# First feed-forward start-up: deferred norm finish and evacuation, private first-weight buffers, and small-tile layout in SBUF

A Trainium2 kernel in Tile, reviewed for correctness before it was run.

## The reference

~~~python
import jax, jax.numpy as jnp
from jax import lax
import numpy as np
D_MODEL = 1024
BATCH = 1
SEQ = 512
DEPTH = 1
CHUNK = 64
Q_BLOCK = 128
D_A = D_MODEL // 2
N_A = 64
H_A = D_A // N_A
LORA_W = max(32, int(round(1.8 * D_A ** 0.5 / 32)) * 32)
LORA_A = max(32, int(round(1.8 * D_A ** 0.5 / 32)) * 32)
LORA_G = max(32, int(round(0.6 * D_A ** 0.8 / 32)) * 32)
LNX_EPS = 64e-5
D_B = D_MODEL // 2
HD_B = 64
H_B = D_B // HD_B
D_FF = ((8 * D_MODEL // 3 + 255) // 256) * 256
RMS_EPS = 1e-6
SHIFT_COLS = 3 * D_A + LORA_W + LORA_A + LORA_G
FOX_COLS = 3 * D_B + H_B
IN_COLS = SHIFT_COLS + FOX_COLS + 2 * D_MODEL
kernel_name = "rwkv7_fox_gated_macaron_block"
def rms_norm(x, g):
    xf = x.astype(jnp.float32)
    y = xf * lax.rsqrt(jnp.mean(xf * xf, axis=-1, keepdims=True) + RMS_EPS)
    return (y * g.astype(jnp.float32)).astype(x.dtype)
def swiglu(h, w1, w3, w2):
    return (jax.nn.silu(h @ w1) * (h @ w3)) @ w2
def token_shift(u, mu):
    prev = jnp.pad(u, ((0, 0), (1, 0), (0, 0)))[:, :-1]
    return u + (prev - u) * mu
def rwkv7_recurrence(r, w, k, v, a, b):
    B, S, H, N = r.shape
    n_chunks = S // CHUNK
    def to_chunks(t):
        return jnp.moveaxis(t, 1, 0).reshape(n_chunks, CHUNK, B, H, N)
    def step(state, inp):
        r_t, w_t, k_t, v_t, a_t, b_t = inp
        sa = jnp.einsum('bhvk,bhk->bhv', state, a_t)
        state = (state * w_t[:, :, None, :]
                 + sa[..., :, None] * b_t[:, :, None, :]
                 + v_t[..., :, None] * k_t[:, :, None, :])
        y_t = jnp.einsum('bhvk,bhk->bhv', state, r_t)
        return state, y_t
    def chunk_step(state, chunk_inp):
        return lax.scan(step, state, chunk_inp)
    xs = tuple(to_chunks(t) for t in (r, w, k, v, a, b))
    state0 = jnp.zeros((B, H, N, N), jnp.float32)
    _, ys = lax.scan(chunk_step, state0, xs)
    return jnp.moveaxis(ys.reshape(S, B, H, N), 0, 1)
def rwkv7_mixer(p, w0, w_up, a0, a_up, g_up, k_k, k_a, r_k, lnx_g, lnx_b):
    B, S, _ = p.shape
    f32 = jnp.float32
    r, k, v, w_lo, a_lo, g_lo = jnp.split(
        p, [D_A, 2 * D_A, 3 * D_A, 3 * D_A + LORA_W, 3 * D_A + LORA_W + LORA_A], axis=-1)
    w_log = -jax.nn.softplus(-(w0 + jnp.tanh(w_lo) @ w_up)) - 0.5
    decay = jnp.exp(-jnp.exp(w_log.astype(f32)))
    a = jax.nn.sigmoid(a0 + a_lo @ a_up)
    g = jax.nn.sigmoid(g_lo) @ g_up
    def heads(t):
        return t.astype(f32).reshape(B, S, H_A, N_A)
    r, k, v, a, decay = heads(r), heads(k), heads(v), heads(a), heads(decay)
    kk = k * k_k.astype(f32).reshape(H_A, N_A)
    kk = kk / jnp.maximum(jnp.sqrt(jnp.sum(kk * kk, axis=-1, keepdims=True)), 1e-12)
    k = k * (1.0 + (a - 1.0) * k_a.astype(f32).reshape(H_A, N_A))
    y = rwkv7_recurrence(r, decay, k, v, -kk, kk * a)
    mu = jnp.mean(y, axis=-1, keepdims=True)
    var = jnp.mean(jnp.square(y - mu), axis=-1, keepdims=True)
    y = ((y - mu) * lax.rsqrt(var + LNX_EPS)).reshape(B, S, D_A)
    y = y * lnx_g.astype(f32) + lnx_b.astype(f32)
    bonus = jnp.sum(r * k * r_k.astype(f32), axis=-1, keepdims=True) * v
    y = (y + bonus.reshape(B, S, D_A)) * g.astype(f32)
    return y.astype(p.dtype)
def forgetting_attention(q, k, v, log_f):
    B, H, S, hd = q.shape
    nb = S // Q_BLOCK
    scale = 1.0 / np.sqrt(hd).astype(np.float32)
    cum = jnp.cumsum(log_f, axis=-1)
    q_blocks = q.reshape(B, H, nb, Q_BLOCK, hd).transpose(2, 0, 1, 3, 4)
    c_blocks = cum.reshape(B, H, nb, Q_BLOCK).transpose(2, 0, 1, 3)
    pos_k = jnp.arange(S)
    def one_block(args):
        i, q_i, c_i = args
        s = jnp.einsum('bhqd,bhkd->bhqk', q_i, k, preferred_element_type=jnp.float32) * scale
        s = s + c_i[..., :, None] - cum[..., None, :]
        pos_q = i * Q_BLOCK + jnp.arange(Q_BLOCK)
        mask = pos_k[None, :] <= pos_q[:, None]
        s = jnp.where(mask, s, -jnp.inf)
        pr = jax.nn.softmax(s, axis=-1)
        return jnp.einsum('bhqk,bhkd->bhqd', pr.astype(v.dtype), v)
    out = lax.map(one_block, (jnp.arange(nb), q_blocks, c_blocks))
    return out.transpose(1, 2, 0, 3, 4).reshape(B, H, S, hd)
def fox_mixer(p, f_bias, q_norm, k_norm):
    B, S, _ = p.shape
    q, k, v, f_lo = jnp.split(p, [D_B, 2 * D_B, 3 * D_B], axis=-1)
    def heads(t):
        return t.reshape(B, S, H_B, HD_B).transpose(0, 2, 1, 3)
    q = rms_norm(heads(q), q_norm)
    k = rms_norm(heads(k), k_norm)
    v = heads(v)
    log_f = jax.nn.log_sigmoid((f_lo + f_bias).astype(jnp.float32)).transpose(0, 2, 1)
    o = forgetting_attention(q, k, v, log_f)
    return o.transpose(0, 2, 1, 3).reshape(B, S, D_B)
def setup_inputs(seed: int = 0) -> dict:
    key = jax.random.key(seed)
    ks = jax.random.split(key, 28)
    L = DEPTH
    f32 = jnp.float32
    def nrm(k, shape, scale):
        return jax.random.normal(k, shape, f32) * scale
    def gain(k, shape):
        return 1.0 + 0.05 * jax.random.normal(k, shape, f32)
    return {
        "x": nrm(ks[0], (BATCH, SEQ, D_MODEL), 1.0),
        "ffn1_norm": gain(ks[1], (L, D_MODEL)),
        "ffn1_w1": nrm(ks[2], (L, D_MODEL, D_FF), D_MODEL ** -0.5),
        "ffn1_w3": nrm(ks[3], (L, D_MODEL, D_FF), D_MODEL ** -0.5),
        "ffn1_w2": nrm(ks[4], (L, D_FF, D_MODEL), D_FF ** -0.5),
        "mix_norm": gain(ks[5], (L, D_MODEL)),
        "w_in": nrm(ks[6], (L, D_MODEL, IN_COLS), D_MODEL ** -0.5),
        "shift_mu": jax.random.uniform(ks[7], (L, SHIFT_COLS), f32),
        "rwkv_w0": jax.random.uniform(ks[8], (L, D_A), f32, -6.5, -1.5),
        "rwkv_w_up": nrm(ks[9], (L, LORA_W, D_A), 0.5 * LORA_W ** -0.5),
        "rwkv_a0": nrm(ks[10], (L, D_A), 0.1),
        "rwkv_a_up": nrm(ks[11], (L, LORA_A, D_A), LORA_A ** -0.5),
        "rwkv_g_up": nrm(ks[12], (L, LORA_G, D_A), LORA_G ** -0.5),
        "rwkv_k_k": 0.85 + 0.05 * jax.random.normal(ks[13], (L, D_A), f32),
        "rwkv_k_a": gain(ks[14], (L, D_A)),
        "rwkv_r_k": nrm(ks[15], (L, H_A, N_A), 0.1),
        "rwkv_lnx_g": gain(ks[16], (L, D_A)),
        "rwkv_lnx_b": nrm(ks[17], (L, D_A), 0.02),
        "rwkv_proj": nrm(ks[18], (L, D_A, D_MODEL), D_A ** -0.5),
        "fox_f_bias": 2.0 + 0.5 * jax.random.normal(ks[19], (L, H_B), f32),
        "fox_q_norm": gain(ks[20], (L, HD_B)),
        "fox_k_norm": gain(ks[21], (L, HD_B)),
        "fox_proj": nrm(ks[22], (L, D_B, D_MODEL), D_B ** -0.5),
        "w_out": nrm(ks[23], (L, D_MODEL, D_MODEL), D_MODEL ** -0.5),
        "ffn2_norm": gain(ks[24], (L, D_MODEL)),
        "ffn2_w1": nrm(ks[25], (L, D_MODEL, D_FF), D_MODEL ** -0.5),
        "ffn2_w3": nrm(ks[26], (L, D_MODEL, D_FF), D_MODEL ** -0.5),
        "ffn2_w2": nrm(ks[27], (L, D_FF, D_MODEL), D_FF ** -0.5),
        "final_norm": gain(jax.random.fold_in(key, 99), (D_MODEL,)),
    }
def reference(x, ffn1_norm, ffn1_w1, ffn1_w3, ffn1_w2, mix_norm, w_in, shift_mu,
              rwkv_w0, rwkv_w_up, rwkv_a0, rwkv_a_up, rwkv_g_up, rwkv_k_k, rwkv_k_a, rwkv_r_k,
              rwkv_lnx_g, rwkv_lnx_b, rwkv_proj, fox_f_bias, fox_q_norm, fox_k_norm, fox_proj,
              w_out, ffn2_norm, ffn2_w1, ffn2_w3, ffn2_w2, final_norm):
    for l in range(DEPTH):
        x = x + 0.5 * swiglu(rms_norm(x, ffn1_norm[l]), ffn1_w1[l], ffn1_w3[l], ffn1_w2[l])
        h = rms_norm(x, mix_norm[l])
        p = h @ w_in[l]
        p_rwkv = token_shift(p[..., :SHIFT_COLS], shift_mu[l])
        p_fox = p[..., SHIFT_COLS:SHIFT_COLS + FOX_COLS]
        gates = jax.nn.sigmoid(p[..., SHIFT_COLS + FOX_COLS:])
        gate_a, gate_b = gates[..., :D_MODEL], gates[..., D_MODEL:]
        y_a = rwkv7_mixer(p_rwkv, rwkv_w0[l], rwkv_w_up[l], rwkv_a0[l], rwkv_a_up[l], rwkv_g_up[l],
                          rwkv_k_k[l], rwkv_k_a[l], rwkv_r_k[l], rwkv_lnx_g[l], rwkv_lnx_b[l]) @ rwkv_proj[l]
        y_b = fox_mixer(p_fox, fox_f_bias[l], fox_q_norm[l], fox_k_norm[l]) @ fox_proj[l]
        x = x + (gate_a * y_a + gate_b * y_b) @ w_out[l]
        x = x + 0.5 * swiglu(rms_norm(x, ffn2_norm[l]), ffn2_w1[l], ffn2_w3[l], ffn2_w2[l])
    return rms_norm(x, final_norm)
_drawn_inputs = setup_inputs
def setup_inputs(seed=0):
    import zlib
    import numpy as np
    out = dict(_drawn_inputs(seed))
    spreads = {}
    factors = {'rwkv_w_up': 8.0,
     'rwkv_a0': 5.371,
     'rwkv_k_k': 4.188,
     'rwkv_k_a': 3.855,
     'rwkv_lnx_g': 4.191,
     'rwkv_lnx_b': 8.0,
     'fox_q_norm': 7.86,
     'fox_k_norm': 8.0,
     'ffn2_norm': 3.047}
    for name, (base, spread) in spreads.items():
        noise = np.random.default_rng([zlib.crc32(name.encode()), seed]).standard_normal(out[name].shape)
        drawn = base * np.exp(spread * noise) if base else spread * noise
        out[name] = __import__('jax').numpy.asarray(drawn.astype(out[name].dtype))
    for name, factor in factors.items():
        out[name] = (out[name] * factor).astype(out[name].dtype)
    return out
~~~

## The kernel before

This version passed the check below.

Parts that the change does not touch are left out, as marked.

~~~python
import math
from contextlib import ExitStack
import concourse.bass as bass
import concourse.tile as tile
from concourse import mybir
from concourse.masks import make_identity
from concourse._compat import with_exitstack
F32 = mybir.dt.float32
F32R = mybir.dt.float32r
BF16 = mybir.dt.bfloat16
AF = mybir.ActivationFunctionType
ALU = mybir.AluOpType
AX = mybir.AxisListType
PSUM = bass.MemoryType.PSUM
DRAM = bass.MemoryType.DRAM
P = 128
T = 512
D = 1024
KD = D // P
DFF = 2816
KF = DFF // P
DA = 512
NP = DA // P
C = 32
NC = T // C
NB = T // P
RMS_EPS = 1e-6
LNX_EPS = 64e-5
DEC = math.exp(-0.5)
PAR_FFN1, PAR_MIX, PAR_FFN2, PAR_MU = 0, 8, 16, 24
PAR_MUA, PAR_MUG = 36, 37
PAR_W0, PAR_A0, PAR_KK, PAR_KA, PAR_RK, PAR_LG, PAR_LB = 38, 42, 46, 50, 54, 58, 62
PAR_Q, PAR_K, PAR_F = 66, 67, 68
PAR_N = 69
COL_W = 3 * DA
COL_G = COL_W + 64
COL_Q = COL_W + 160
COL_KF = COL_Q + 512
COL_VF = COL_KF + 512
COL_F = COL_VF + 512
COL_GA = COL_F + 8
COL_GB = COL_GA + D
# ... lines 43 to 49 left out
):
    nc = tc.nc
    dve, act, pool, pe = nc.vector, nc.scalar, nc.gpsimd, nc.tensor
    cp = ctx.enter_context(tc.tile_pool(name="cp", bufs=1))
    xp = ctx.enter_context(tc.tile_pool(name="xp", bufs=1))
    wp = ctx.enter_context(tc.tile_pool(name="wp", bufs=2))
    tp = ctx.enter_context(tc.tile_pool(name="tp", bufs=4))
    pm = ctx.enter_context(tc.tile_pool(name="pm", bufs=2, space=PSUM))
    pr = ctx.enter_context(tc.tile_pool(name="pr", bufs=3, space=PSUM))
    pf = ctx.enter_context(tc.tile_pool(name="pf", bufs=3, space=PSUM))
    dp = ctx.enter_context(tc.tile_pool(name="dp", bufs=1, space=DRAM))
    def bank(name, pool_=None):
        pool_ = pool_ or pm
        return pool_.tile([P, T], F32, tag="b", name=name)
    def tmp(name, shape=(P, T), dt=F32, tag="t", **kw):
        return tp.tile(list(shape), dt, tag=tag, name=name, **kw)
    ident = cp.tile([P, P], F32, name="ident")
    make_identity(nc, ident)
    identb = cp.tile([P, P], BF16, name="identb")
    dve.tensor_copy(identb[:], ident[:])
    ones = cp.tile([P, P], F32, name="ones")
    dve.memset(ones[:], 1.0)
    onesr = cp.tile([P, P], F32R, name="onesr")
    dve.tensor_copy(onesr[:], ones[:])
    bones = tmp("bones", (P, P))
    dve.memset(bones[:], 0.0)
    dve.memset(bones[0:64, 0:64], 1.0)
    dve.memset(bones[64:128, 64:128], 1.0)
    center = cp.tile([P, P], F32R, name="center")
    dve.scalar_tensor_tensor(center[:], bones[:], -1.0 / 64, ident[:], op0=ALU.mult, op1=ALU.add)
    bonesr = cp.tile([P, P], F32R, name="bonesr")
    dve.tensor_copy(bonesr[:], bones[:])
    epsr = cp.tile([P, 1], F32, name="epsr")
    dve.memset(epsr[:], RMS_EPS)
    epsl = cp.tile([P, 1], F32, name="epsl")
    dve.memset(epsl[:], LNX_EPS)
    onec = cp.tile([P, 1], F32, name="onec")
    gmask = cp.tile([P, 2, C], F32, name="gmask")
    dmask = cp.tile([P, P], BF16, name="dmask")
    sel = cp.tile([P, 8], F32, name="sel")
    def load_raw(aps, kt, n):
        raw = wp.tile([P, kt, n], F32, tag="raw", name="raw", bufs=3)
        for c0, src in aps:
            nc.sync.dma_start(raw[:, :, c0:c0 + src.shape[1]],
                              src.rearrange("(k p) c -> p k c", p=P))
        return raw
    def split_w(raw, kt, n, eng=None, own=None):
        if own is None:
            hi = wp.tile([P, kt, n], F32R, tag="whi", name="whi", bufs=2)
            lo = wp.tile([P, kt, n], F32R, tag="wlo", name="wlo", bufs=2)
        else:
            hi, lo = [xp.tile([P, kt, n], F32R, tag=f"x{i}{own}", name=f"own{i}{own}") for i in "hl"]
        act.copy(hi[:], raw[:])
        (eng or dve).tensor_tensor(lo[:], raw[:], hi[:].bitcast(F32), op=ALU.subtract)
        return hi, lo
    def load_w(aps, kt, n, eng=None, own=None):
        return split_w(load_raw(aps, kt, n), kt, n, eng, own)
    def mm3(ps, whi, wlo, xhi, xlo, first, last):
        pe.matmul(ps, whi, xhi, start=first, stop=False)
        pe.matmul(ps, whi, xlo, start=False, stop=False)
        return pe.matmul(ps, wlo, xhi, start=False, stop=last)
    def ln_act(out, in_, **kw):
        pre = act.preload_act_table_set("natural_log_exp_and_others")
        tc.keep_in_program_order(pre)
        tc.keep_in_program_order(act.activation(out, in_, AF.Ln, **kw))
    def exact(ps, mat, src):
        hi, lo = tmp("shi", dt=F32R), tmp("slo", dt=F32R)
        act.copy(hi[:], src)
        dve.tensor_tensor(lo[:], src, hi[:].bitcast(F32), op=ALU.subtract)
        pe.matmul(ps, mat[:], hi[:], start=True, stop=False)
        pe.matmul(ps, mat[:], lo[:], start=False, stop=True)
    def split(dst_hi, dst_lo, src, hi_eng="act"):
        cast = act.copy(dst_hi, src) if hi_eng == "act" else dve.tensor_copy(dst_hi, src)
        dve.tensor_tensor(dst_lo, src, dst_hi.bitcast(F32), op=ALU.subtract)
        return cast
    xctx = ExitStack()
    rtp = xctx.enter_context(tc.tile_pool(name="xr1", bufs=1, side="right"))
    xT = [rtp.tile([P, T], F32, name=f"xT{c}") for c in range(KD)]
    class Norm:
        def __init__(s, gain):
            s.hi, s.lo, s.gain, s.n = [None] * KD, [None] * KD, gain, 0
            s.acc = None
            s.rstd = None
        def scale(s, c, eng=None):
            g = pc(s.gain + c)
            hi = xp.tile([P, T], F32R, tag=f"xh{c}", name=f"xh{c}")
            lo = xp.tile([P, T], F32R, tag=f"xl{c}", name=f"xl{c}")
            if eng is act:
                act.activation(hi[:], xT[c][:], AF.Copy, scale=g)
            else:
                dve.tensor_scalar(hi[:], xT[c][:], g, None, op0=ALU.mult)
            dve.scalar_tensor_tensor(lo[:], xT[c][:], g, hi[:].bitcast(F32),
                                     op0=ALU.mult, op1=ALU.subtract)
            s.hi[c], s.lo[c] = hi, lo
        def square(s, c, eng=None):
            if s.n == 0:
                s.acc = xp.tile([P, T], F32, tag="acc", name="acc", bufs=2)
                act.activation(s.acc[:], xT[c][:], AF.Square)
            else:
                sq = tmp("sq")
                act.activation(sq[:], xT[c][:], AF.Square)
                if s.n < KD - 1:
                    s.tail = (eng or pool).tensor_tensor(s.acc[:], s.acc[:], sq[:], op=ALU.add)
                else:
                    s.last = sq
            s.n += 1
        def add(s, c):
            s.scale(c)
            s.square(c)
        def finish(s):
            ps = bank("ssum", pr)
            dve.tensor_tensor(s.acc[:], s.acc[:], s.last[:], op=ALU.add)
            exact(ps[:], onesr, s.acc[:])
            ln = tmp("rln")
            ln_act(ln[:], ps[:], bias=epsr[:, 0:1], scale=1.0 / D)
            s.rstd = xp.tile([P, T], F32, tag="rstd", name="rstd")
            act.activation(s.rstd[:], ln[:], AF.Exp, scale=-0.5)
        def cols(s, ps, whi, wlo, m, holes=()):
            mms = []
            for k in range(KD):
                with tc.issue_after(holes.pop(0).ins) if holes else ExitStack():
                    mms.append(mm3(ps, whi[:, k, 0:m], wlo[:, k, 0:m], s.hi[k][:], s.lo[k][:], k == 0, k == KD - 1))
            return mms
    par = cp.tile([P, PAR_N], F32, name="par")
    def pc(i):
        return par[:, i:i + 1]
    g1 = rtp.tile([8, P], F32, name="g1")
    nc.scalar.dma_start(g1[:], ffn1_norm[0].rearrange("(a b) -> a b", b=P))
    warm = bank("warm", pf)
    for _ in range(8):
        pe.matmul(warm[:, 0:P], ones[:], ones[:], start=True, stop=True)
    gtp = bank("gtp", pr)
    pe.transpose(gtp[:, 0:8], g1[:], ident[0:8, 0:8])
    dve.tensor_copy(par[:, 0:8], gtp[:, 0:8])
    nrm = Norm(PAR_FFN1)
    with tc.tile_pool(name="x0", bufs=1) as x0:
        xin = [x0.tile([P, NB, D // 4], F32, name=f"xin{g}") for g in range(4)]
        first = []
        for g in range(4):
            nc.sync.dma_start(xin[g][:], x[0, :, g * 256:(g + 1) * 256].rearrange("(b p) c -> p b c", p=P))
            for w, at in ((ffn1_w1, 0), (ffn1_w3, 1)):
                if g == at:
                    first.append(load_raw([(0, w[0][:, 0:P])], KD, P))
        for c in range(KD):
            ps = bank("xtp", pr)
            for b in range(NB):
                pe.transpose(ps[:, b * P:(b + 1) * P], xin[c // 2][:, b, (c % 2) * P:(c % 2 + 1) * P], ident[:])
            cx = act.copy(xT[c][:], ps[:])
            nrm.scale(c, act if (85 >> c) & 1 else dve)
            for i, at in enumerate((0, 2)):
                if c == at:
                    first[i] = (bank(f"f{i}"), split_w(first[i], KD, P, (dve, pool)[i]))
            for i, at in enumerate((0, 2)):
                for k in range(KD):
                    if c == max(k, at) if k <= at else c == k:
                        ps, (wh, wl) = first[i]
                        mm3(ps[:], wh[:, k, :], wl[:, k, :], nrm.hi[k][:], nrm.lo[k][:], k == 0, k == KD - 1)
        with tc.issue_after(cx.ins):
            for c in range(KD):
                nrm.square(c, pool if c < 3 else dve)
    pin = pool.memset(onec[:], 1.0)
    tc.keep_in_program_order(pin)
    rows = rtp.tile([PAR_N, P], F32, name="rows")
    loraw = rtp.tile([P, DA], F32, name="loraw")
    uw, ux = [rtp.tile([96, DA], F32R, name=n) for n in ("uw", "ux")]
    q0, q1, q2 = slice(0, 32), slice(32, 64), slice(64, 96)
    def f32(ap):
        return ap.bitcast(F32)
    pool.memset(rows[:], 0.0)
    def masks():
# ... lines 220 to 251 left out
    def place_params():
        ptp = bank("ptp")
        pe.transpose(ptp[:, 0:PAR_N], rows[:], ident[0:PAR_N, 0:PAR_N])
        dve.tensor_copy(par[:, 8:PAR_N], ptp[:, 8:PAR_N])
        dve.tensor_scalar(par[:, PAR_Q:PAR_Q + 1], par[:, PAR_Q:PAR_Q + 1], 0.125, None, op0=ALU.mult)
        pool.tensor_copy(uw[q0], loraw[q0, :])
        pool.tensor_copy(uw[q1], loraw[q0, :])
        pool.tensor_tensor(uw[q2], loraw[q0, :], f32(uw[q0]), op=ALU.subtract)
        pool.tensor_copy(ux[q0], loraw[q1, :])
        pool.tensor_copy(ux[q2], loraw[q1, :])
        pool.tensor_copy(ux[q1], loraw[q1, :])
        pool.tensor_tensor(ux[q1], loraw[q1, :], f32(ux[q1]), op=ALU.subtract)
    def ffn(nrm, w1, w3, w2, nxt, during=(), first=None, final=None):
        with tc.tile_pool(name="hp", bufs=1) as hp:
            hh, hl = [], []
            for j in range(KF):
                c0 = j * P
                if j == 0 and first:
                    pa, pb = [f[0] for f in first]
                else:
                    pa = bank("pa")
                    pb = bank("pb", pr)
                    for ps, w in ((pa, w1), (pb, w3)):
                        nrm.cols(ps[:], *load_w([(0, w[0][:, c0:c0 + P])], KD, P), P)
                if j == 0:
                    nrm.finish()
                if j in during:
                    with tc.issue_after(pin.ins):
                        during[j]()
                a = tmp("fa")
                dve.tensor_tensor(a[:], pa[:], nrm.rstd[:], op=ALU.mult)
                sa = tmp("fs")
                act.activation(sa[:], a[:], AF.Silu)
                b = tmp("fb")
                dve.tensor_tensor(b[:], pb[:], nrm.rstd[:], op=ALU.mult)
                h = tmp("fh")
                dve.tensor_tensor(h[:], b[:], sa[:], op=ALU.mult)
                hi = hp.tile([P, T], F32R, name=f"hh{j}")
                lo = hp.tile([P, T], F32R, name=f"hl{j}")
                split(hi[:], lo[:], h[:], "dve")
                hh.append(hi)
                hl.append(lo)
            cuts = ((0, 8), (8, 8), (16, 6))
            for m in range(KD - (final is not None)):
                ps = bank("pd")
                for k0, kn in cuts:
                    wh, wl = load_w([(0, w2[0][k0 * P:(k0 + kn) * P, m * P:(m + 1) * P])], kn, P)
                    for k in range(k0, k0 + kn):
                        mm3(ps[:], wh[:, k - k0, :], wl[:, k - k0, :], hh[k][:], hl[k][:], k == 0, k == KF - 1)
                dve.scalar_tensor_tensor(xT[m][:], ps[:], 0.5, xT[m][:], op0=ALU.mult, op1=ALU.add)
                nxt(m)
            if final is not None:
                m = KD - 1
                quarters = [(k0, min(4, KF - k0)) for k0 in range(0, KF, 4)]
                ws = [load_w([(0, w2[0][k0 * P:(k0 + kn) * P, m * P:(m + 1) * P])], kn, P, own=i)
                      for i, (k0, kn) in enumerate(quarters)]
                for h in range(2):
                    ps = bank("pd")
                    cols = slice(h * T // 2, (h + 1) * T // 2)
                    for (k0, kn), (wh, wl) in zip(quarters, ws):
                        for k in range(k0, k0 + kn):
                            mm3(ps[:, 0:T // 2], wh[:, k - k0, :], wl[:, k - k0, :], hh[k][:, cols], hl[k][:, cols],
                                k == 0, k == KF - 1)
                    dve.scalar_tensor_tensor(xT[m][:, cols], ps[:, 0:T // 2], 0.5, xT[m][:, cols],
                                             op0=ALU.mult, op1=ALU.add)
                    final(h)
    mix = Norm(PAR_MIX)
    xsave = dp.tile([KD, P, T], F32, name="xsave")
    def mix_add(c):
        nc.gpsimd.dma_start(xsave[c], xT[c][:])
        mix.add(c)
    ffn(nrm, ffn1_w1, ffn1_w3, ffn1_w2, mix_add, {2: load_params, 4: masks, 10: place_params}, first)
    W = w_in[0]
    def win(c0, n=P):
        return [(0, W[:, c0:c0 + n])]
    nrm2 = Norm(PAR_FFN2)
    with ExitStack() as mx:
        rp = mx.enter_context(tc.tile_pool(name="rp", bufs=1))
        holes = []
        sctx = ExitStack()
        sp = sctx.enter_context(tc.tile_pool(name="sp", bufs=1))
        G = [[sp.tile([P, NC, 2, C], F32, name=f"G{p}{q}", tag=f"G{p}{q}") for q in range(2)] for p in range(NP)]
        BKs = [sp.tile([P, NC, 2, C], F32, name=f"BK{p}", tag=f"BK{p}") for p in range(NP)]
        def duo(tag, name, dt=F32):
            return sp.tile([P, 2, T], dt, name=name, tag=tag)
        codes = duo("RD0", "codes", F32R)
        Ls = duo("RD1", "Ls")
        spare = [h[:, i] for h in (duo("RD2", "spare0"), duo("RD3", "spare1")) for i in range(2)]
        Tall = sp.tile([P, 2 * C * C], F32, name="Tall", tag="Tall")
        nka = rp.tile([P, NP], F32, name="nka")
        dve.tensor_scalar(nka[:], par[:, PAR_KA:PAR_KA + NP], -1.0, None, op0=ALU.mult)
        tiny = rp.tile([P, 2], F32, name="tiny")
        dve.memset(tiny[:, 0:1], 1e-24)
        dve.memset(tiny[:, 1:2], -1e-24)
        omu = rp.tile([P, PAR_W0 - PAR_MU], F32, name="omu")
        dve.tensor_scalar(omu[:], par[:, PAR_MU:PAR_W0], -1.0, 1.0, op0=ALU.mult, op1=ALU.add)
        def shifted(o, src, rows, mu):
            act.activation(o[0:rows, :], src[0:rows, :], AF.Copy, scale=omu[0:rows, mu - PAR_MU:mu - PAR_MU + 1])
            dve.scalar_tensor_tensor(o[0:rows, 1:T], src[0:rows, 0:T - 1], pc(mu)[0:rows, :], o[0:rows, 1:T],
                                     op0=ALU.mult, op1=ALU.add)
        mix.finish()
        tc.keep_in_program_order(act.preload_act_table_set("sigmoid_and_others"))
        psa, psg = bank("pl"), bank("pl")
        mix.cols(psa[0:72, :], *load_w([(0, W[:, COL_W:COL_W + 64]), (64, W[:, COL_F:COL_F + 8])], KD, 72), 72)
        mix.cols(psg[0:96, :], *load_w(win(COL_G, 96), KD, 96), 96)
        rc = rp.tile([P, NB], F32, name="rc")
        rps = bank("rct", pr)
        for b in range(NB):
            pe.transpose(rps[:, b * P:(b + 1) * P], mix.rstd[:, b * P:(b + 1) * P], ident[:])
        dve.tensor_copy(rc[:], rps[:, 0:T:P])
        la = rp.tile([P, T], F32, name="la", tag="la")
        lg = tmp("lg")
        lgsave = dp.tile([96, T], F32, name="lgsave")
        fz = la
        def normed(ps, rows=P):
            u = tmp("u")
            dve.tensor_tensor(u[0:rows, :], ps[0:rows, :], mix.rstd[0:rows, :], op=ALU.mult)
            return u
        u = normed(psa, 72)
        shifted(la, u, 64, PAR_MUA)
        dve.tensor_scalar(fz[64:72, :], u[64:72, :], pc(PAR_F)[64:72, :], None, op0=ALU.add)
        u = normed(psg, 96)
        shifted(lg, u, 96, PAR_MUG)
# ... lines 375 to 387 left out
        for p in range(NP):
            za.append((zslots[2 * p], zslots[2 * p + 1]))
            for i, (w_, x_, par0, o) in enumerate(((uw, lw, PAR_W0, zslots[2 * p]), (ux, lx, PAR_A0, zslots[2 * p + 1]))):
                ps = bank("pz", (pr, pf)[i])
                pe.matmul(ps[:], w_[0:96, p * P:(p + 1) * P], x_[0:96, :], start=True, stop=True)
                tc.keep_in_program_order(act.activation(o, ps[:], AF.Sigmoid, bias=pc(par0 + p)))
        logs = tc.keep_in_program_order(act.preload_act_table_set("natural_log_exp_and_others"))
        xctx.close()
        fctx = ExitStack()
        vtp = fctx.enter_context(tc.tile_pool(name="vtp", bufs=1, side="right"))
        pctx = ExitStack()
        t2 = pctx.enter_context(tc.tile_pool(name="t2", bufs=1, side="right"))
        cmask = t2.tile([P, T], F32, name="cmask")
        pool.memset(cmask[:], 1.0)
        pool.memset(cmask[:].rearrange("p (c t) -> p c t", t=C)[:, :, 0:1], 0.0)
        PC = rp.tile([P, NP, NC], F32, name="PC")
        Ld = dp.tile([P, C, C], F32, name="Ld")
        Td = dp.tile([P, C, C], F32, name="Td")
        V4 = rp.tile([P, NP, T], F32, name="V4", tag="V4")
        vs = [V4[:, p] for p in range(NP)]
        bsave = dp.tile([NP, P, T], F32, name="bsave")
        ch = lambda t: t[:].rearrange("p (c t) -> p c t", t=C)
        alt = {"Pi": Tall[:, 0:T], "kk": Tall[:, T:2 * T], "Pp": Tall[:, 2 * T:2 * T + NC * (C + 1)]}
        def prep(name, p, n=T):
            if p % 2 == 0:
                return alt[name]
            t = t2.tile([P, n], F32, name=name, tag=name)
            return t[:]
        def work(name, dt=F32):
            late = name in ("kka", "rk", "bon")
            return t2.tile([P, T], dt, name=name, tag="sb" if late else "sa", bufs=3 if late else 5)
        def column(c0, p, o, mu):
            ps = bank("pk")
            mms = mix.cols(ps[:], *load_w(win(c0 + p * P), KD, P), P)
            u = t2.tile([P, T], F32, name="u", tag="u", bufs=3)
            dve.tensor_tensor(u[:], ps[:], mix.rstd[:], op=ALU.mult)
            shifted(o, u, P, PAR_MU + mu + p)
            return mms
        gsave = dp.tile([2 * KD, P, T], F32, name="gsave")
        def plain_gate(m):
            ps = bank("pgt")
            mms = mix.cols(ps[:], *load_w(win(COL_GA + m * P), KD, P), P)
            g = xp.tile([P, T], F32, tag="acc", name="gs", bufs=2)
            if m < NP:
                dve.tensor_tensor(g[:], ps[:], mix.rstd[:], op=ALU.mult)
            else:
                act.copy(g[:], ps[:])
            nc.gpsimd.dma_start(gsave[m], g[:])
            return mms
        def step(p):
            if p % 3 == 0:
                k, r = spare[2], spare[3]
            else:
                k, r = [t2.tile([P, T], F32, name=f"{n}{p}")[:] for n in "kr"]
            v = vs[p]
            cz, a = za[p]
            BK = BKs[p]
            column(DA, p, k, 4)
            kk = prep("kk", p)
            act.activation(kk[:], k[:], AF.Copy, scale=pc(PAR_KK + p))
            sq = work("ksq")
            act.activation(sq[:], kk[:], AF.Square)
            hi, lo = work("khi", F32R), work("klo", F32R)
            split(hi[:], lo[:], sq[:])
            t = work("kt")
            act.activation(t[:], a[:], AF.Identity, bias=nka[:, p:p + 1], scale=pc(PAR_KA + p))
            dve.scalar_tensor_tensor(k[:], t[:], 1.0, k[:], op0=ALU.add, op1=ALU.mult)
# ... lines 455 to 486 left out
            gps = [pr.tile([P, 8, 2, C], F32, tag="b", name="gp") for _ in range(2)]
# ... lines 488 to 524 left out
        t2 = fctx.enter_context(tc.tile_pool(name="fx", bufs=1, side="right"))
# ... lines 526 to 528 left out
        TT = t2.tile([P, 2 * T], F32, tag="pt", name="TT")
        pool.memset(TT[:], 0.0)
        pool.memset(TT[:, 0:C * C:C + 1], 1.0)
        TT = TT[:].rearrange("p (a b) -> p a b", b=C)
        prod = t2.tile([P, C * C // 4], F32, name="prod", tag="tr", bufs=2)
# ... lines 534 to 549 left out
        def half(q):
            return slice(q * 64, (q + 1) * 64)
        def gate(c0, m, g):
            ps = bank("pgt")
            mix.cols(ps[:], *load_w(win(c0 + m * P), KD, P), P, holes)
            dve.tensor_tensor(g, ps[:], mix.rstd[:], op=ALU.mult)
            with tc.issue_after(qks["last"].ins):
                qks["tanh"] = act.activation(g, g, AF.Tanh, scale=0.5)
        def early(n):
            m = n + NP + 3
            g = xp.tile([P, T], F32, tag="acc", name="gs", bufs=2)
            gate(COL_GA, m, g[:])
            nc.sync.dma_start(gsave[m], g[:])
        def load_qk(p, holes=()):
            both = []
            for c0, par0 in ((COL_Q, PAR_Q), (COL_KF, PAR_K)):
                o = t2.tile([P, T], F32, name=f"qk{c0}{p}", tag=f"qk{c0}{p}")
                ps = bank("pq")
                mix.cols(ps[:], *load_w(win(c0 + p * P), KD, P), P, holes)
                if p < NP // 2:
                    act.copy(o[:], ps[:])
                else:
                    dve.tensor_tensor(o[:], ps[:], mix.rstd[:], op=ALU.mult)
                both.append((o, par0))
            qks[p] = both
        def norm_qk(p):
            if p < NP // 2:
                for o, par0 in qks[p]:
                    dve.tensor_tensor(o[:], o[:], mix.rstd[:], op=ALU.mult)
            sums = []
            for o, par0 in qks[p]:
                sq = tmp("qsq")
                act.activation(sq[:], o[:], AF.Square)
                ps = bank("pq2", pf)
                exact(ps[:], bonesr, sq[:])
                sums.append(ps)
            for (o, par0), ps in zip(qks[p], sums):
                rn = tmp("qrn")
                act.activation(rn[:], ps[:], AF.Ln, bias=epsr[:, 0:1], scale=1.0 / 64)
                qks["last"] = act.activation(rn[:], rn[:], AF.Exp, scale=-0.5)
                dve.scalar_tensor_tensor(o[:], o[:], pc(par0), rn[:], op0=ALU.mult, op1=ALU.mult)
            qks[p] = [o for o, par0 in qks[p]]
        qks = {}
        vw = [load_w([(0, W[k0 * P:(k0 + 2) * P, COL_VF:COL_VF + 512])], 2, 512, dve) for k0 in range(0, KD, 2)]
        vt = []
        vps = [bank(f"pv{b}", q_) for b, q_ in zip(range(NB), (pm, pm, pf, pf))]
        for kg, (wh, wl) in enumerate(vw):
            for b in range(NB):
                bs = slice(b * P, (b + 1) * P)
                for k in range(2):
                    kk = kg * 2 + k
                    mm3(vps[b][:], mix.hi[kk][:, bs], mix.lo[kk][:, bs], wh[:, k, :], wl[:, k, :],
                        kk == 0, kk == KD - 1)
        for b in range(NB):
            o = vtp.tile([P, T], F32, name=f"vt{b}", tag=f"vt{b}")
            act.activation(o[:], vps[b][:], AF.Copy, scale=rc[:, b:b + 1])
            vt.append(o)
        plain_gate(NP)
        plain_gate(NP + 1)
        load_qk(0)
        load_qk(1)
        ahead = plain_gate(NP + 2)[-1]
        with tc.issue_after(inv.ins):
            norm_qk(0)
        RD = [sp.tile([P, 2, NP, 2, 64], F32, name=f"RD{i}", tag=f"RD{i}") for i in range(4)]
# ... lines 615 to 622 left out
        def stage(c):
            vp = pr.tile([P, NP, 2, 64], F32, tag="b", name="vp")
            for p in range(NP):
                pe.transpose(vp[0:64, p].rearrange("p a b -> p (a b)"), vs[p][:, c * C:(c + 2) * C], ident[:])
            bp = pr.tile([P, NP, 2, 64], F32, tag="b", name="bp")
# ... lines 628 to 637 left out
        for c in range(NC):
            R, Rn, Dt = Rs[c % 4], Rs[(c + 1) % 4], Ds[c % 4]
            cs = slice(c * C, (c + 1) * C)
            xps = pr.tile([P, 2, 64], F32, tag="b", name="xps")
            for p, q in heads():
                o = (p // 2) * 64 + q * C
                with tc.issue_after(ahead.ins):
                    hx = pe.matmul(xps[o:o + C, p % 2, :], G[p][q][:, c, 0, :], R[:, p, q, :], start=True, stop=True,
                                   tile_position=(0, o))
            Xs = sp.tile([P, 2, 64], F32, tag="Xs", name="Xs", bufs=2)
            dve.tensor_copy(Xs[:], xps[:])
            ups = pr.tile([P, 2, 64], F32, tag="b", name="ups")
            for p in range(NP):
                h = half(p // 2)
                hu = pe.matmul(ups[h, p % 2, :], Tb[h, p % 2, c, :], Xs[h, p % 2, :], start=True, stop=True)
            for i in range(2):
                act.copy(R[64:96, 2 * i:2 * i + 2, 0, :], ups[64 * i:64 * i + 32])
                act.copy(R[0:32, 2 * i:2 * i + 2, 1, :], ups[64 * i + 32:64 * i + 64])
            if c + 1 < NC:
                sps = pr.tile([P, NP, 64], F32, tag="b", name="sps")
                for p, q in heads():
                    hs = pe.matmul(sps[half(q), p, :], Dt[:, p, q, :], R[:, p, q, :], start=True, stop=True)
                for q in range(2):
                    decay = dve.tensor_tensor(Rn[half(q), :, q, :], sps[half(q)],
                                      PC[half(q), :, c:c + 1].broadcast_to([64, NP, 64]), op=ALU.mult)
            holes += [hx, hx, hu, hu, hs, hs]
            if c == 0:
                begun = decay
            if c % 2 == 0 and c + 2 < NC:
                stage(c + 2)
            yps = pr.tile([P, NP, C], F32, tag="b", name="yps")
            for p, q in heads():
                pe.matmul(yps[half(q), p, :], R[:, p, q, :], G[p][q][:, c, 1, :], start=True, stop=True)
            act.copy(V4[:, :, cs], yps[:])
        aside = mx.enter_context(ExitStack())
        aside.enter_context(tc.issue_after(begun.ins))
        FR = slice(64, 72)
        nf = tmp("nf", (72, T))
        act.activation(nf[FR, :], fz[FR, :], AF.Abs)
        act.activation(nf[FR, :], nf[FR, :], AF.Exp, scale=-1.0)
        act.activation(nf[FR, :], nf[FR, :], AF.Ln, bias=onec[FR, 0:1])
        dve.scalar_tensor_tensor(nf[FR, :], fz[FR, :], 0.0, nf[FR, :], op0=ALU.min, op1=ALU.subtract)
        dve.tensor_tensor_scan(fz[FR, :], ones[FR, 0:1].broadcast_to([8, T]), nf[FR, :], initial=0.0, op0=ALU.mult, op1=ALU.subtract)
        klc = [t2.tile([P, T], F32R, name=f"klc{q}", tag=f"klc{q}") for q in range(2)]
        for q in range(2):
# ... lines 683 to 691 left out
        pts = t2.tile([P, 2, T], F32, tag="pt", name="pts")
        qb = [rp.tile([P, T], F32R, name="qb0", tag="la"), t2.tile([P, T], F32R, name="qb1", tag="qb1")]
        for p in range(NP):
            qp, kp = qks[p]
            qa = [t2.tile([P, T], F32R, tag=f"qa{q}", name=f"qa{q}") for q in range(2)]
            kb = [t2.tile([P, T], F32R, tag=f"kb{q}", name=f"kb{q}") for q in range(2)]
# ... lines 698 to 701 left out
                dve.tensor_tensor(qa[q][g_, :], qp[h_, :], f32(qa[q][h_, :]), op=ALU.subtract)
                dve.tensor_copy(kb[q][h_, :], kp[h_, :])
                dve.tensor_copy(kb[q][g_, :], kp[h_, :])
                dve.tensor_tensor(klc[q][h_, :], kp[h_, :], f32(kb[q][h_, :]), op=ALU.subtract)
                act.copy(qb[q][h_, :], qp[h_, :])
                dve.tensor_copy(qb[q][g_, :], sel[g_, h:h + 1].broadcast_to([64, T]))
            mx_ = [tp.tile([P, 2 * NB], F32, tag=f"mx{q}", name=f"mx{q}", bufs=2) for q in range(2)]
            for i, bl in enumerate(((0, 1), (2,), (3,))):
                at = {b: sum(c + 1 for c in bl[:j]) * P for j, b in enumerate(bl)}
                w = sum(b + 1 for b in bl) * P
                lps, trs = [], []
                for q in range(2):
                    lp = pf.tile([P, T], F32, tag="b", name="lp")
                    lps.append(lp)
                    for b in bl:
                        n, bs = (b + 1) * P, slice(b * P, (b + 1) * P)
                        l = lp[:, at[b]:at[b] + n]
                        pe.matmul(l, qa[q][:, bs], kb[q][:, 0:n], start=True, stop=False)
                        pe.matmul(l, qb[q][:, bs], klc[q][:, 0:n], start=False, stop=False)
                        pe.matmul(l[:, b * P:n], identb[:], dmask[:], start=False, stop=True)
                for q in range(2):
                    pt, mx = pts[:, q], mx_[q]
                    for b in bl:
                        n, mb = (b + 1) * P, mx[:, b:b + 1]
                        l = lps[q][:, at[b]:at[b] + n]
                        dve.tensor_reduce(mb, l, axis=AX.X, op=ALU.max, negate=True)
                        act.activation(pt[:, at[b]:at[b] + n], l, AF.Exp, bias=mb, accum_out=mx[:, NB + b:NB + b + 1])
                    sb_ = mx[:, NB + bl[0]:NB + bl[-1] + 1]
                    dve.reciprocal(sb_, sb_)
                    for b in bl:
                        v = pt[:, at[b]:at[b] + (b + 1) * P]
                        dve.tensor_scalar(v, v, mx[:, NB + b:NB + b + 1], None, op0=ALU.mult)
                for q in range(2):
                    tpp = lps[q]
                    for k in range(w // P):
                        pe.transpose(tpp[:, k * P:(k + 1) * P], pts[:, q, k * P:(k + 1) * P], ident[:])
                    tr = t2.tile([P, T], F32, tag="tr", name="tr", bufs=2)
                    act.copy(tr[:, 0:w], tpp[:, 0:w])
                    trs.append(tr)
                av = lps[1]
                for j, b in enumerate(bl):
                    for k in range(b + 1):
                        o = at[b] + k * P
                        for q in range(2):
                            h = 2 * p + q
                            pe.matmul(av[half(q), j * P:(j + 1) * P], vt[k][:, h * 64:(h + 1) * 64],
                                      trs[q][:, o:o + P], start=k == 0, stop=k == b)
                dve.tensor_copy(qp[:, bl[0] * P:(bl[-1] + 1) * P], av[:, 0:len(bl) * P])
                if p == 0 and i < 2:
                    load_qk(i + 2, holes)
                    norm_qk(i + 2)
                elif 3 * p + i < 3 * NP - 1:
                    early(3 * p - 2 + i)
            yb.append(qp)
        def proj(m, wt, y):
            wh, wl = load_w([(0, wt[0][:, m * P:(m + 1) * P])], NP, P)
# ... lines 758 to 776 left out
        parts = [[t2.tile([P, T], F32R, tag=f"{n}{q}", name=f"y{n}{q}")[:] for q in range(2)] for n in ("qa", "kb", "klc")]
        parts.append([rp.tile([P, T], F32R, tag="la", name="yla")[:], t2.tile([P, T], F32R, tag="qb1", name="yqb")[:]])
# ... lines 779 to 800 left out
        for p in range(NP):
            o = vtp.tile([P, T], F32R, name=f"yh{p}", tag=f"vt{p}")
            l = t2.tile([P, T], F32R, name=f"yl{p}", tag=f"qk{COL_KF}{p}")
# ... lines 804 to 822 left out
        rtp = ctx.enter_context(tc.tile_pool(name="xr2", bufs=1, side="right"))
        xT[:] = [rtp.tile([P, T], F32, name=f"xS{c}") for c in range(KD)]
# ... lines 825 to 827 left out
        ml = [sp.tile([P, NP, T], F32R, name="ml0", tag="Tall"), rp.tile([P, NP, T], F32R, name="ml1", tag="V4")]
# ... lines 829 to 845 left out
    fp = ctx.enter_context(tc.tile_pool(name="fin", bufs=1, side="right"))
    fg = fp.tile([P, D], F32, name="fg")
    nc.gpsimd.dma_start(fg[:], final_norm.unsqueeze(0).broadcast_to([P, D]))
    O = fp.tile([P, NB, D], F32, name="O")
    acc = fp.tile([P, T], F32, name="facc")
    sq7 = fp.tile([P, T], F32, name="sq7")
    fr = fp.tile([P, NB], F32, name="fr")
    def tokens(m, b0, nb):
        ps = pr.tile([P, nb, P], F32, tag="b", name="ot")
# ... lines 855 to 887 left out
_INS = ['x', 'ffn1_norm', 'ffn1_w1', 'ffn1_w3', 'ffn1_w2', 'mix_norm', 'w_in', 'shift_mu',
# ... lines 889 to 891 left out
def kernel(**inputs):
# ... lines 893 to 897 left out
    for name in _INS:
        a = np.ascontiguousarray(inputs[name])
        arrays[f"in_{name}_dram"] = a
        args.append(nc.dram_tensor(f"in_{name}_dram", a.shape, mybir.dt.from_np(a.dtype), kind="ExternalInput").ap())
    o = nc.dram_tensor("out_0_dram", (1, T, D), F32, kind="ExternalOutput").ap()
# ... lines 903 to 907 left out
~~~

## The change

The start of the first feed-forward layer should keep the tensor engine busy while the RMS statistic is formed. The norm's finish is split into `gather`, `sums` and `root`. Column block 1 begins its matmuls in a spare PSUM bank before block 0 is evacuated. The first two weight blocks get their own buffers in the short-lived `x0` pool, so the rotating weight slots are free earlier. The permanent `ones` tile becomes a view of `onesr`, and small tiles are padded or moved to change where later tiles land in SBUF.

~~~diff
--- before.py
+++ after.py
@@ -31,8 +31,9 @@
 PAR_MUA, PAR_MUG = 36, 37
 PAR_W0, PAR_A0, PAR_KK, PAR_KA, PAR_RK, PAR_LG, PAR_LB = 38, 42, 46, 50, 54, 58, 62
 PAR_Q, PAR_K, PAR_F = 66, 67, 68
 PAR_N = 69
+PAD = 32
 COL_W = 3 * DA
 COL_G = COL_W + 64
 COL_Q = COL_W + 160
 COL_KF = COL_Q + 512
@@ -66,12 +67,13 @@
     ident = cp.tile([P, P], F32, name="ident")
     make_identity(nc, ident)
     identb = cp.tile([P, P], BF16, name="identb")
     dve.tensor_copy(identb[:], ident[:])
-    ones = cp.tile([P, P], F32, name="ones")
-    dve.memset(ones[:], 1.0)
+    ones_ = tmp("ones", (P, P))
+    dve.memset(ones_[:], 1.0)
     onesr = cp.tile([P, P], F32R, name="onesr")
-    dve.tensor_copy(onesr[:], ones[:])
+    dve.tensor_copy(onesr[:], ones_[:])
+    ones = onesr[:].bitcast(F32)
     bones = tmp("bones", (P, P))
     dve.memset(bones[:], 0.0)
     dve.memset(bones[0:64, 0:64], 1.0)
     dve.memset(bones[64:128, 64:128], 1.0)
@@ -86,20 +88,23 @@
     onec = cp.tile([P, 1], F32, name="onec")
     gmask = cp.tile([P, 2, C], F32, name="gmask")
     dmask = cp.tile([P, P], BF16, name="dmask")
     sel = cp.tile([P, 8], F32, name="sel")
-    def load_raw(aps, kt, n):
-        raw = wp.tile([P, kt, n], F32, tag="raw", name="raw", bufs=3)
+    def load_raw(aps, kt, n, raw=None):
+        if raw is None:
+            raw = wp.tile([P, kt, n], F32, tag="raw", name="raw", bufs=3)
         for c0, src in aps:
             nc.sync.dma_start(raw[:, :, c0:c0 + src.shape[1]],
                               src.rearrange("(k p) c -> p k c", p=P))
         return raw
     def split_w(raw, kt, n, eng=None, own=None):
         if own is None:
             hi = wp.tile([P, kt, n], F32R, tag="whi", name="whi", bufs=2)
             lo = wp.tile([P, kt, n], F32R, tag="wlo", name="wlo", bufs=2)
+        elif isinstance(own, int):
+            hi, lo = [xp.tile([P, kt, n], F32R, tag=f"x{i}{own}", name=f"own{i}{own}") for i in "hl"]
         else:
-            hi, lo = [xp.tile([P, kt, n], F32R, tag=f"x{i}{own}", name=f"own{i}{own}") for i in "hl"]
+            hi, lo = own
         act.copy(hi[:], raw[:])
         (eng or dve).tensor_tensor(lo[:], raw[:], hi[:].bitcast(F32), op=ALU.subtract)
         return hi, lo
     def load_w(aps, kt, n, eng=None, own=None):
@@ -111,14 +116,18 @@
     def ln_act(out, in_, **kw):
         pre = act.preload_act_table_set("natural_log_exp_and_others")
         tc.keep_in_program_order(pre)
         tc.keep_in_program_order(act.activation(out, in_, AF.Ln, **kw))
-    def exact(ps, mat, src):
+    def halved(src):
         hi, lo = tmp("shi", dt=F32R), tmp("slo", dt=F32R)
         act.copy(hi[:], src)
         dve.tensor_tensor(lo[:], src, hi[:].bitcast(F32), op=ALU.subtract)
-        pe.matmul(ps, mat[:], hi[:], start=True, stop=False)
-        pe.matmul(ps, mat[:], lo[:], start=False, stop=True)
+        return hi, lo
+    def summed(ps, mat, parts):
+        for i, part in enumerate(parts):
+            pe.matmul(ps, mat[:], part[:], start=i == 0, stop=i == 1)
+    def exact(ps, mat, src):
+        summed(ps, mat, halved(src))
     def split(dst_hi, dst_lo, src, hi_eng="act"):
         cast = act.copy(dst_hi, src) if hi_eng == "act" else dve.tensor_copy(dst_hi, src)
         dve.tensor_tensor(dst_lo, src, dst_hi.bitcast(F32), op=ALU.subtract)
         return cast
@@ -155,16 +164,23 @@
             s.n += 1
         def add(s, c):
             s.scale(c)
             s.square(c)
-        def finish(s):
-            ps = bank("ssum", pr)
+        def gather(s):
             dve.tensor_tensor(s.acc[:], s.acc[:], s.last[:], op=ALU.add)
-            exact(ps[:], onesr, s.acc[:])
+            s.parts = halved(s.acc[:])
+        def sums(s):
+            s.ps = bank("ssum", pr)
+            summed(s.ps[:], onesr, s.parts)
+        def root(s):
             ln = tmp("rln")
-            ln_act(ln[:], ps[:], bias=epsr[:, 0:1], scale=1.0 / D)
+            ln_act(ln[:], s.ps[:], bias=epsr[:, 0:1], scale=1.0 / D)
             s.rstd = xp.tile([P, T], F32, tag="rstd", name="rstd")
             act.activation(s.rstd[:], ln[:], AF.Exp, scale=-0.5)
+        def finish(s):
+            s.gather()
+            s.sums()
+            s.root()
         def cols(s, ps, whi, wlo, m, holes=()):
             mms = []
             for k in range(KD):
                 with tc.issue_after(holes.pop(0).ins) if holes else ExitStack():
@@ -176,30 +192,32 @@
     g1 = rtp.tile([8, P], F32, name="g1")
     nc.scalar.dma_start(g1[:], ffn1_norm[0].rearrange("(a b) -> a b", b=P))
     warm = bank("warm", pf)
     for _ in range(8):
-        pe.matmul(warm[:, 0:P], ones[:], ones[:], start=True, stop=True)
+        pe.matmul(warm[:, 0:P], ones_[:], ones_[:], start=True, stop=True)
     gtp = bank("gtp", pr)
     pe.transpose(gtp[:, 0:8], g1[:], ident[0:8, 0:8])
     dve.tensor_copy(par[:, 0:8], gtp[:, 0:8])
     nrm = Norm(PAR_FFN1)
     with tc.tile_pool(name="x0", bufs=1) as x0:
         xin = [x0.tile([P, NB, D // 4], F32, name=f"xin{g}") for g in range(4)]
+        own = [[x0.tile([P, KD, P], F32R, name=f"first{i}{w}") for i in "hl"] for w in range(2)]
+        wraw = [x0.tile([P, KD, P], F32, name=f"wraw{w}") for w in range(2)]
         first = []
         for g in range(4):
             nc.sync.dma_start(xin[g][:], x[0, :, g * 256:(g + 1) * 256].rearrange("(b p) c -> p b c", p=P))
             for w, at in ((ffn1_w1, 0), (ffn1_w3, 1)):
                 if g == at:
-                    first.append(load_raw([(0, w[0][:, 0:P])], KD, P))
+                    first.append(load_raw([(0, w[0][:, 0:P])], KD, P, wraw[at]))
         for c in range(KD):
             ps = bank("xtp", pr)
             for b in range(NB):
                 pe.transpose(ps[:, b * P:(b + 1) * P], xin[c // 2][:, b, (c % 2) * P:(c % 2 + 1) * P], ident[:])
             cx = act.copy(xT[c][:], ps[:])
             nrm.scale(c, act if (85 >> c) & 1 else dve)
             for i, at in enumerate((0, 2)):
                 if c == at:
-                    first[i] = (bank(f"f{i}"), split_w(first[i], KD, P, (dve, pool)[i]))
+                    first[i] = (bank(f"f{i}"), split_w(first[i], KD, P, (dve, pool)[i], own[i]))
             for i, at in enumerate((0, 2)):
                 for k in range(KD):
                     if c == max(k, at) if k <= at else c == k:
                         ps, (wh, wl) = first[i]
@@ -262,36 +280,51 @@
         pool.tensor_copy(ux[q1], loraw[q1, :])
         pool.tensor_tensor(ux[q1], loraw[q1, :], f32(ux[q1]), op=ALU.subtract)
     def ffn(nrm, w1, w3, w2, nxt, during=(), first=None, final=None):
         with tc.tile_pool(name="hp", bufs=1) as hp:
-            hh, hl = [], []
+            hh, hl, done = [], [], []
+            def evacuate():
+                while done:
+                    j, pa, pb = done.pop(0)
+                    a = tmp("fa")
+                    dve.tensor_tensor(a[:], pa[:], nrm.rstd[:], op=ALU.mult)
+                    sa = tmp("fs")
+                    act.activation(sa[:], a[:], AF.Silu)
+                    b = tmp("fb")
+                    dve.tensor_tensor(b[:], pb[:], nrm.rstd[:], op=ALU.mult)
+                    h = tmp("fh")
+                    dve.tensor_tensor(h[:], b[:], sa[:], op=ALU.mult)
+                    hi = hp.tile([P, T], F32R, name=f"hh{j}")
+                    lo = hp.tile([P, T], F32R, name=f"hl{j}")
+                    split(hi[:], lo[:], h[:], "dve")
+                    hh.append(hi)
+                    hl.append(lo)
             for j in range(KF):
                 c0 = j * P
+                early = j == 1 and first
                 if j == 0 and first:
                     pa, pb = [f[0] for f in first]
                 else:
-                    pa = bank("pa")
+                    pa = bank("pa", pf if early else pm)
                     pb = bank("pb", pr)
                     for ps, w in ((pa, w1), (pb, w3)):
-                        nrm.cols(ps[:], *load_w([(0, w[0][:, c0:c0 + P])], KD, P), P)
+                        mms = nrm.cols(ps[:], *load_w([(0, w[0][:, c0:c0 + P])], KD, P), P)
+                        if early and w is w1:
+                            with tc.issue_after(mms[-1].ins):
+                                nrm.sums()
+                            nrm.root()
+                            evacuate()
                 if j == 0:
-                    nrm.finish()
+                    nrm.gather()
+                    if not first:
+                        nrm.sums()
+                        nrm.root()
                 if j in during:
                     with tc.issue_after(pin.ins):
                         during[j]()
-                a = tmp("fa")
-                dve.tensor_tensor(a[:], pa[:], nrm.rstd[:], op=ALU.mult)
-                sa = tmp("fs")
-                act.activation(sa[:], a[:], AF.Silu)
-                b = tmp("fb")
-                dve.tensor_tensor(b[:], pb[:], nrm.rstd[:], op=ALU.mult)
-                h = tmp("fh")
-                dve.tensor_tensor(h[:], b[:], sa[:], op=ALU.mult)
-                hi = hp.tile([P, T], F32R, name=f"hh{j}")
-                lo = hp.tile([P, T], F32R, name=f"hl{j}")
-                split(hi[:], lo[:], h[:], "dve")
-                hh.append(hi)
-                hl.append(lo)
+                done.append((j, pa, pb))
+                if nrm.rstd is not None:
+                    evacuate()
             cuts = ((0, 8), (8, 8), (16, 6))
             for m in range(KD - (final is not None)):
                 ps = bank("pd")
                 for k0, kn in cuts:
@@ -339,13 +372,14 @@
         spare = [h[:, i] for h in (duo("RD2", "spare0"), duo("RD3", "spare1")) for i in range(2)]
         Tall = sp.tile([P, 2 * C * C], F32, name="Tall", tag="Tall")
         nka = rp.tile([P, NP], F32, name="nka")
         dve.tensor_scalar(nka[:], par[:, PAR_KA:PAR_KA + NP], -1.0, None, op0=ALU.mult)
-        tiny = rp.tile([P, 2], F32, name="tiny")
+        tiny = rp.tile([P, PAD], F32, name="tiny")
         dve.memset(tiny[:, 0:1], 1e-24)
         dve.memset(tiny[:, 1:2], -1e-24)
         omu = rp.tile([P, PAR_W0 - PAR_MU], F32, name="omu")
         dve.tensor_scalar(omu[:], par[:, PAR_MU:PAR_W0], -1.0, 1.0, op0=ALU.mult, op1=ALU.add)
+        PC = rp.tile([P, NP, NC], F32, name="PC")
         def shifted(o, src, rows, mu):
             act.activation(o[0:rows, :], src[0:rows, :], AF.Copy, scale=omu[0:rows, mu - PAR_MU:mu - PAR_MU + 1])
             dve.scalar_tensor_tensor(o[0:rows, 1:T], src[0:rows, 0:T - 1], pc(mu)[0:rows, :], o[0:rows, 1:T],
                                      op0=ALU.mult, op1=ALU.add)
@@ -394,14 +428,15 @@
         logs = tc.keep_in_program_order(act.preload_act_table_set("natural_log_exp_and_others"))
         xctx.close()
         fctx = ExitStack()
         vtp = fctx.enter_context(tc.tile_pool(name="vtp", bufs=1, side="right"))
+        vts = [vtp.tile([P, T], F32, name=f"vt{b}", tag=f"vt{b}") for b in range(NB)]
+        vtp.tile([P, 48], F32, name="vtpad", tag="vtpad")
         pctx = ExitStack()
         t2 = pctx.enter_context(tc.tile_pool(name="t2", bufs=1, side="right"))
         cmask = t2.tile([P, T], F32, name="cmask")
         pool.memset(cmask[:], 1.0)
         pool.memset(cmask[:].rearrange("p (c t) -> p c t", t=C)[:, :, 0:1], 0.0)
-        PC = rp.tile([P, NP, NC], F32, name="PC")
         Ld = dp.tile([P, C, C], F32, name="Ld")
         Td = dp.tile([P, C, C], F32, name="Td")
         V4 = rp.tile([P, NP, T], F32, name="V4", tag="V4")
         vs = [V4[:, p] for p in range(NP)]
@@ -600,9 +635,9 @@
                     kk = kg * 2 + k
                     mm3(vps[b][:], mix.hi[kk][:, bs], mix.lo[kk][:, bs], wh[:, k, :], wl[:, k, :],
                         kk == 0, kk == KD - 1)
         for b in range(NB):
-            o = vtp.tile([P, T], F32, name=f"vt{b}", tag=f"vt{b}")
+            o = vts[b]
             act.activation(o[:], vps[b][:], AF.Copy, scale=rc[:, b:b + 1])
             vt.append(o)
         plain_gate(NP)
         plain_gate(NP + 1)
@@ -704,9 +739,9 @@
                 dve.tensor_copy(kb[q][g_, :], kp[h_, :])
                 dve.tensor_tensor(klc[q][h_, :], kp[h_, :], f32(kb[q][h_, :]), op=ALU.subtract)
                 act.copy(qb[q][h_, :], qp[h_, :])
                 dve.tensor_copy(qb[q][g_, :], sel[g_, h:h + 1].broadcast_to([64, T]))
-            mx_ = [tp.tile([P, 2 * NB], F32, tag=f"mx{q}", name=f"mx{q}", bufs=2) for q in range(2)]
+            mx_ = [tp.tile([P, PAD], F32, tag=f"mx{q}", name=f"mx{q}", bufs=2) for q in range(2)]
             for i, bl in enumerate(((0, 1), (2,), (3,))):
                 at = {b: sum(c + 1 for c in bl[:j]) * P for j, b in enumerate(bl)}
                 w = sum(b + 1 for b in bl) * P
                 lps, trs = [], []
~~~

## The check

The check is the build for the chip, then a run in the instruction-level simulator with its race detector on. The run must end, and the outputs must be finite and agree with the reference within bounds. The ways it can end:

A. it passes
B. a data race: two accesses to the same memory (SBUF, PSUM or DRAM) that nothing orders, a PSUM bank conflict among them
C. a semaphore race: a wait that different increments can meet, or an increment or clear that is not ordered with a wait and can change what the wait sees
D. deadlock or hang: instructions wait on each other for ever, whether the build finds the cycle, the simulator stops, or the run times out
E. NaN or inf turns up in an output or on the way
F. wrong values: finite, but they differ from the reference by more than the check allows
G. a read of memory that was never written or still holds another tile's data, or an access out of bounds
H. the build refuses the kernel: no space, an operand or instruction that the hardware rules do not allow, or a check of the builder such as low-precision accumulation
I. the chip stops the program with an error

## The review, before the run

**PSUM at the start of ffn1 (highest risk).** `pm`, `pr` and `pf` take 2+3+3 = 8 banks, which is all of PSUM by the Trainium skill's page "PSUM — Partial Sum Buffer".
- `f0` and `f1` fill `pm` and are not evacuated during trip j=0, because `nrm.rstd` is still None.
- A j=1 `pa` in `pm` would wait on an evacuation that itself waits for `sums` behind those matmuls. `bank("pa", pf if early else pm)` avoids that cycle, since `pf` has held only `warm`.
- `pb` is requested before `ssum` in `pr` but written after it. Slots go by first write, so the order is `ssum`, then `pb`, with the `xtp` banks already drained by `act.copy`.
- At j=2 `pa` returns to `pm`, after `evacuate()` has read `f0` and `f1`.

**Order of the norm.** `gather` writes `shi` and `slo`. `sums` reads them on PE behind `mms[-1]`, a backward edge only. `root` writes `rstd`, and `evacuate` then reads it. The table preload and `Ln` keep their program order.

**Tag `t`, 4 slots.** `shi` and `slo` stay live across the j=1 `w1` matmuls. No other `t` tile is needed before `sums`: `load_w` takes none, `ln` takes a third slot and `fa` a fourth. Both halves free once `sums` has read them. No cycle.

**Evacuation counts.** With `first`, j=0 is queued, drained inside j=1 after `w1`, and j=1 is drained at its end. Each later trip drains its own entry. `hh` and `hl` get 22 entries in order. Without `first`, j=0 runs `gather`, `sums` and `root`, then evacuates as before. `evacuate` unpacks its own local `j, pa, pb`.

**`x0` buffers.** Six new 4 KiB tiles raise `x0` from 16 to 40 KiB. `hp` at the same level takes 44 × 2 KiB = 88 KiB, so this is not the peak. All uses of `own` and `wraw` lie inside the `with`; afterwards only `f[0]`, a bank, is used. The dispatch on `own` is sound: None, int (0 included), or a pair.

**`ones`.** `ones_` is a scratch tile read by the warm-up matmuls and by the copy into `onesr`. The kept `ones` is an F32 view of rounded 1.0, which is exact. The visible later use, `ones[FR, 0:1].broadcast_to`, slices an access pattern as other code does. `onesr` is permanent, so the view never goes stale.

**SBUF space (tight).** The mixer's visible tiles sum to about 207 KiB against roughly 208 KiB usable, per the skill's "SBUF — State Buffer". If small tiles round to 64 bytes, the change is −512 (`ones`) + 256 (four `mx` slots) + 64 (`tiny`) + 192 (`vtpad`) = 0. With 32-byte rounding it is +160. With rounding to 64, and if both ends of the space are multiples of 2048, the `hp` base and the tiles below `vtpad` are both 1856 modulo 2048, so the numbers look chosen for that.

**Padded tiles.** `mx` columns 8 to 31 are never written, but the visible reads stay in columns 0 to 7. `tiny` is written in columns 0 and 1; its reads lie in omitted lines and are presumably single bias columns.

**`vts` and `PC`.** Only the request moved; pool, tag and writers are the same. `yh{p}` still follows `vt{b}` on the same tag.

**Numerics.** The same sums run in the same order; `mix.finish()` is the same sequence.

The least trusted place is `vtp.tile([P, 48], F32, name="vtpad", tag="vtpad")`. It is a tile that nothing writes or reads, in the tightest phase. It needs no slot and nothing waits on it, so it should only enlarge the pool. A builder objection or an overflow by a few bytes is the main remaining way to fail.

Chances: A 88, B 1, C 1, D 3, E 1, F 1, G 1, H 4, I 0.
Forecast: A.

## The result

The version passed the check. It also gave the right result on a Trainium2 chip.

## Why

The result is a pass in the simulator and a right result on the chip. No earlier try and no run with a part left out is shown, so the reasons below come from the code. Every slip named here is not run.

**PSUM banks in the first layer.** The pools take 2 + 3 + 3 = 8 banks, which the Trainium skill's page "PSUM — Partial Sum Buffer" gives as all there are. `f0` and `f1` fill `pm`. During trip j=0 nothing empties them, because `nrm.rstd` is still None.
- In code order come `f0` and `f1`, then the j=1 `w1` matmuls, then `nrm.sums()`, `nrm.root()` and `evacuate()`.
- `bank("pa", pf if early else pm)` puts the j=1 `pa` in a pool that has held only `warm`, so its matmuls need nothing from the later `evacuate()`.
- With `pm` there, the j=1 matmuls would wait for a bank held since earlier in the code. Its release is the read in the later `evacuate()`, which needs `rstd`. That needs `sums`, which `with tc.issue_after(mms[-1].ins):` places behind the waiting matmuls. This would be a deadlock.
- `ssum` and `pb` both use `pr`. `ssum` is written first, and neither needs the other's release. At j=2 `pa` is back in `pm`, whose two banks the j=1 `evacuate()` has read.

**Order of the norm.** The edge from `mms[-1]` to `sums` runs forward in code order. `gather` comes before both. `evacuate` reads `rstd` only after `root` has set it. The guard `if nrm.rstd is not None:` keeps the j=0 entry queued; without it the j=0 multiply would index None while the kernel is traced.

**Four slots of tag `t`.** `shi` and `slo` stay live across the j=1 `w1` matmuls. `load_w` takes no tile of this tag. `rln` and `fa` find the other two slots, and the halves are freed by `sums`, which comes earlier in the code than `fs`. Earlier on, `ones_` and `bones` hold two of these slots. The warm-up matmuls and vector instructions that free them need nothing from the squares that follow.

**The `ones` view.** `ones = onesr[:].bitcast(F32)` points at a permanent tile, and 1.0 is exact in it. Had the name stayed on the scratch tile, the later `ones[FR, 0:1].broadcast_to` would be one more accessor of that tile, so its slot of tag `t` could not be released before that read.

**Private weight buffers.** `own` and `wraw` are touched only inside the `x0` block. After it only the banks `f[0]` are used. `hp` may reuse that space, but all readers of the old tiles precede its first write in code order. The test `isinstance(own, int)` keeps the last layer's integer keys, 0 included, on their old path.

**Space.** `x0` grows from 16 to 40 KiB, below the 88 KiB that `hp` takes after it closes. In the mixer the small changes come to −512 + 384 + 96 + 192 = +160 bytes per partition if tiles round to 32 bytes. The build accepted this, and also accepted `vtpad`, which nothing visible writes or reads.

**Not settled.** The actual addresses, the margin left in SBUF and any gain in speed are not shown. Reads in the lines left out, such as those of `tiny`, rest on the pass alone.

## On a chip

The simulator pass alone left open whether silicon would give the same values; the chip run shown closes that for its inputs. The speed on the chip stays open, since no timing is shown.

## The review in hindsight

The forecast was right. The deciding step was the bank count: `f0` and `f1` keep `pm` full, and `bank("pa", pf if early else pm)` "avoids that cycle". It then checked that the `sums` edge points backward to work already issued, and that `ssum` is written before `pb`. Those lines close the deadlock, the main danger of this change.

Some steps were thinner. The space argument leans on "If small tiles round to 64 bytes", a rounding that nothing shown supports, and its totals of "about 207 KiB" and "1856 modulo 2048" are given without working. The other branch, +160 bytes with 32-byte rounding, follows from the tile shapes.

It also did not count `ones_` and `bones` as holders of tag `t` at the start, nor ask what orders `hp` after the enlarged `x0`. Both turn out safe. It rightly gave the remaining space risk to H rather than dismissing it.

## What to carry to other kernels

When the emptying of a PSUM bank is put off until after later matmuls, count the banks held at that moment and check that those matmuls take theirs from a pool with a free one. Write the holder, the waiter and the releasing read in code order; a release that depends on the waiter is a deadlock if no other bank or slot that the waiter could take can come free. When a permanent tile becomes a scratch tile, find every later use of the old name and check that it points at storage that lasts.
